# A change to a kernel

A Trainium2 kernel in raw Bass. Each change is traced through the code before it is run; then its result is given, and at the end why.

## The inputs

From the reference program:

~~~python
D_MODEL = 1024
BATCH = 1
SEQ = 512
DEPTH = 2
HEAD_DIM = 64
SSD_WIDTH = D_MODEL // 2
SSD_HEADS = SSD_WIDTH // HEAD_DIM
SSD_GROUPS = 2
SSD_STATE = 128
SSD_CONV = 4
SSD_CHUNK = 128
SSD_CONV_DIM = SSD_WIDTH + 2 * SSD_GROUPS * SSD_STATE
SB_WIDTH = D_MODEL // 4
SB_HEADS = SB_WIDTH // HEAD_DIM
SB_BLOCK = 128
NSA_WIDTH = D_MODEL // 4
NSA_HEADS = NSA_WIDTH // HEAD_DIM
CMP_LEN = 32
CMP_STRIDE = 16
SEL_BLOCK = 64
SEL_TOPK = 16
WINDOW = 512
NSA_QBLOCK = 128
FORCE_SCORE = 1e9
MIX_WIDTH = SSD_WIDTH + SB_WIDTH + NSA_WIDTH
ROT_DIM = HEAD_DIM // 4
ROPE_THETA = 500000.0
PEER_HEADS = 8
N_KEYS = 128
N_EXPERTS = N_KEYS * N_KEYS
PEER_TOPK = 16
PEER_QDIM = 256
PEER_TOKEN_BLOCK = 128
NORM_EPS = 1e-6
IN_SIZES = (SSD_WIDTH, SSD_CONV_DIM, SSD_HEADS, 3 * SB_WIDTH, NSA_WIDTH, 6 * HEAD_DIM, 3 * NSA_HEADS)
IN_DIM = sum(IN_SIZES)
IN_SPLITS = tuple(sum(IN_SIZES[:i + 1]) for i in range(len(IN_SIZES) - 1))
kernel_name = "hybrid_ssd_stickbreak_nsa_peer"
def setup_inputs(seed: int = 0) -> dict:
    key = jax.random.key(seed)
    ks = jax.random.split(key, 24)
    L, D = DEPTH, D_MODEL
    nrm = lambda k, shape, scale: jax.random.normal(k, shape, jnp.float32) * scale
    dt0 = jnp.exp(jax.random.uniform(ks[5], (L, SSD_HEADS), jnp.float32, math.log(1e-3), math.log(1e-1)))
    return {
        "x": nrm(ks[0], (BATCH, SEQ, D), 1.0),
        "norm1_w": 1.0 + nrm(ks[1], (L, D), 0.02),
        "w_in": nrm(ks[2], (L, D, IN_DIM), D ** -0.5),
        "conv_w": nrm(ks[3], (L, SSD_CONV, SSD_CONV_DIM), SSD_CONV ** -0.5),
        "conv_b": nrm(ks[4], (L, SSD_CONV_DIM), 0.02),
        "dt_bias": dt0 + jnp.log(-jnp.expm1(-dt0)),
        "a_log": jnp.log(jax.random.uniform(ks[6], (L, SSD_HEADS), jnp.float32, 1.0, 16.0)),
        "d_skip": 1.0 + nrm(ks[7], (L, SSD_HEADS), 0.02),
        "ssd_norm_w": 1.0 + nrm(ks[8], (L, SSD_WIDTH), 0.02),
        "sb_out_w": 1.0 + nrm(ks[9], (L, SB_WIDTH), 0.02),
        "nsa_q_norm_w": 1.0 + nrm(ks[10], (L, HEAD_DIM), 0.02),
        "nsa_k_norm_w": 1.0 + nrm(ks[11], (L, 3, HEAD_DIM), 0.02),
        "nsa_cmp_pos": nrm(ks[12], (L, 2, CMP_LEN, HEAD_DIM), 0.1),
        "nsa_cmp_w": nrm(ks[13], (L, 2, CMP_LEN * HEAD_DIM, HEAD_DIM), (CMP_LEN * HEAD_DIM) ** -0.5),
        "nsa_out_w": 1.0 + nrm(ks[14], (L, NSA_WIDTH), 0.02),
        "w_out": nrm(ks[15], (L, MIX_WIDTH, D), MIX_WIDTH ** -0.5),
        "norm2_w": 1.0 + nrm(ks[16], (L, D), 0.02),
        "peer_w_q": nrm(ks[17], (L, D, PEER_HEADS * PEER_QDIM), D ** -0.5),
        "peer_sub_keys": nrm(ks[18], (L, 2, N_KEYS, PEER_QDIM // 2), (PEER_QDIM // 2) ** -0.5),
        "peer_u": nrm(ks[19], (L, N_EXPERTS, D), D ** -0.5),
        "peer_v": nrm(ks[20], (L, N_EXPERTS, D), (PEER_HEADS * PEER_TOPK) ** -0.5),
    }
def setup_inputs(seed=0):
    import zlib
    import numpy as np
    out = dict(_drawn_inputs(seed))
    spreads = {}
    factors = {'conv_b': 2.833,
     'd_skip': 6.479,
     'ssd_norm_w': 3.981,
     'sb_out_w': 5.266,
     'nsa_q_norm_w': 5.759,
     'nsa_k_norm_w': 6.968,
     'nsa_out_w': 5.031,
     'norm2_w': 8.0}
    for name, (base, spread) in spreads.items():
        noise = np.random.default_rng([zlib.crc32(name.encode()), seed]).standard_normal(out[name].shape)
        drawn = base * np.exp(spread * noise) if base else spread * noise
        out[name] = __import__('jax').numpy.asarray(drawn.astype(out[name].dtype))
    for name, factor in factors.items():
        out[name] = (out[name] * factor).astype(out[name].dtype)
    return out
~~~

## The kernel

This version passes the check below. Parts that the changes do not touch are left out, as marked.

~~~python
from contextlib import ExitStack
import numpy as np
import concourse.bass as bass
from concourse import mybir
DEPTH, SEQ, D, P = 2, 512, 1024, 128
BLOCKS = SEQ // P
KT = D // P
HD = 64
SSD_W, SSD_H, SSD_N, TAPS = 512, 8, 128, 4
SB_H, NSA_H = 4, 4
CMP_LEN, CMP_STRIDE, CMP_PAD = 32, 16, 32
PEER_H, TOPK, KEYS = 8, 16, 128
EXPERTS = KEYS * KEYS
SLOTS = PEER_H * TOPK
# ... lines 15 to 19 left out
VBW = 256 + 2 * HD + 12 + 8
S_XS, S_B, S_C, S_Z, S_SBQ, S_SBK, S_VB, S_NA, S_CMP, S_OUT, S_Q = 0, 2, 3, 4, 6, 7, 8, 10, 12, 13, 17
W_SLOTS = 25
W_RING = 3
PAIRS = BLOCKS // 2
STEPS = DEPTH * PAIRS
# ... lines 26 to 37 stand in the diff
    for name, piece in pieces.items():
        piece = np.asarray(piece, np.float32)
        table[name] = (at, at + piece.shape[-1])
        at += piece.shape[-1]
        parts.append(piece)
    return np.ascontiguousarray(np.concatenate(parts, -1))
def constants():
    i = np.arange(P)
    row, col = i[:, None], i[None, :]
    last = np.arange(CMP_PAD) * CMP_STRIDE + CMP_LEN - 1
    token = np.arange(SEQ).reshape(BLOCKS, P).T
    visible = np.broadcast_to(last[None, None, None, :] <= token[:, :, None, None], (P, BLOCKS, NSA_H, CMP_PAD)).reshape(P, -1)
    inv = np.float32(500000.0) ** (-np.arange(0, 16, 2, dtype=np.float32) / np.float32(16))
    angle = (np.arange(SEQ, dtype=np.float32)[:, None] * inv[None, :]).astype(np.float32)
    rope = np.concatenate([np.cos(angle), np.sin(angle)], 1).reshape(BLOCKS, P, 16)
    return packed({
# ... lines 54 to 56 left out
        "ones": np.ones((P, 1)),
        "neg_ones": -np.ones((P, 1)),
        "later": np.where(row > col, NEG, 0.0),
        "stay": row < col,
        "stay_neg": np.where(row < col, 0.0, NEG),
        "causal_neg": np.where(col <= row, 0.0, NEG),
        "iota": np.broadcast_to(i[:TOPK], (P, TOPK)),
        "cmp_neg": np.where(visible, 0.0, NEG),
        "cmp_any": token >= CMP_LEN - 1,
        "neg_half": np.full((P, 1), -0.5),
        "head_of": (row // CMP_PAD) == np.arange(NSA_H)[None, :],
# ... lines 68 to 71 left out
def parameters(a):
    out = []
    for l in range(DEPTH):
        wide = lambda v: np.broadcast_to(v.reshape(1, -1), (P, v.size))
        k = a["nsa_k_norm_w"][l]
        out.append(packed({
            "conv_w": a["conv_w"][l].reshape(TAPS, KT, P).transpose(2, 1, 0).reshape(P, -1),
            "conv_b": by_dim(a["conv_b"][l]),
            "pos": np.concatenate([a["nsa_cmp_pos"][l, 1].T, a["nsa_cmp_pos"][l, 0].T], 0),
            "keys": a["peer_sub_keys"][l].transpose(2, 0, 1).reshape(P, -1),
            "n1w": by_dim(a["norm1_w"][l]),
            "catw": by_dim(np.concatenate([a["ssd_norm_w"][l], a["sb_out_w"][l], a["nsa_out_w"][l]])),
            "n2w": by_dim(a["norm2_w"][l]),
            "n2w_wide": wide(a["norm2_w"][l]),
            "dtb": wide(a["dt_bias"][l]), "alog": wide(a["a_log"][l]), "dskip": wide(a["d_skip"][l]),
            "qkw": wide(np.concatenate([k[0], k[1], k[2]] + [a["nsa_q_norm_w"][l]] * NSA_H)),
        }, PARAM))
    return np.stack(out)
def weight_slots(a):
    out = np.zeros((DEPTH, W_SLOTS, P, KT, 256), np.float32)
    for l in range(DEPTH):
        w = a["w_in"][l].reshape(KT, P, -1).transpose(1, 0, 2)
        cut = lambda lo, n: w[:, :, lo:lo + n]
        out[l, S_XS], out[l, S_XS + 1] = cut(XS0, 256), cut(XS0 + 256, 256)
        out[l, S_B], out[l, S_C] = cut(BM0, 256), cut(CM0, 256)
# ... lines 97 to 99 left out
        out[l, S_VB + 1, :, :, 0:VBW - 256] = np.concatenate([cut(VS, HD), cut(VW, HD), cut(GATE0, 12), cut(DT0, 8)], 2)
        out[l, S_NA] = np.concatenate([cut(VC, HD), cut(KC, HD), cut(KS, HD), cut(KW, HD)], 2)
        out[l, S_NA + 1] = cut(NQ0, 256)
        cw = a["nsa_cmp_w"][l].reshape(2, CMP_LEN, HD, HD).transpose(0, 2, 1, 3).reshape(2, HD, -1)
        out[l, S_CMP] = np.concatenate([cw[1], cw[0]], 0).reshape(P, KT, 256)
# ... lines 105 to 112 left out
SLOT_END += [f"q{2 * h + 1}" for h in range(PEER_H)]
def phases():
    head = [("n1a", 0, .3), ("n1b", 0, 0), ("n1c", 0, .3), ("n1t0", 1.8, 0), ("n1t1", 1.8, 0), ("n1e0", 0, 1.3), ("n1e1", 0, 1.3)]
    for j in range(18):
        head.append((f"u{j}", 3.45, 0))
        if 2 <= j < 10:
            head.append((f"cv{j - 2}", 0, 1.5))
        if 3 <= j < 11:
            head.append((f"cs{j - 3}", 0, 0))
# ... lines 122 to 124 left out
    cost = dict(u=(3, 0), sz=(1.2, 0), sr=(4, 0), so=(1.2, 0), sp=(0, 1.6), dt=(0, .6), xt=(.8, 0), np=(0, 1.8), dl=(1.8, 0), cb=(.5, 0),
                dm=(0, 1.3), nt=(.6, 0), yp=(3.5, 0), ya=(0, 1.2), ys=(0, 1.3))
    middle = [(x, *cost.get(x[0] if x[0] == "u" else x[:2], (0, 0))) for x in order.split()]
    cmp_ = [("cz", 0, 1.2)] + [(f"cm{i}", 1.7, 0) for i in range(4)]
    cmp_ += [("cr", 0, .5), ("ct", .3, 0), ("k0", 0, 1), ("k1", 0, 0), ("k2", 0, .8), ("kt", .2, 0), ("ke", 0, 0), ("cs", 1, 0), ("cx0", 0, .9),
             ("ca", 0, 0), ("cx1", 0, 1.2), ("cp", .3, 0), ("ce", 0, 0), ("oc", .9, 0), ("og", 0, .7)]
    att = [(f"t{k}", 2.5 if k < 8 else 3.5, .7) for k in range(ATT + 5)]
    att[13:13] = [("nc0", 0, 2), ("nd0", 0, 0), ("nr0", 0, 0), ("ng0", 0, 0)]
    att += [("nc1", 0, 2), ("nd1", 0, 0), ("nr1", 0, 0), ("ng1", 0, 0)]
    tail = [("mt0", 1.8, 0), ("mt1", 1.8, 0), ("me0", 0, 1.3), ("me1", 0, 1.3)]
# ... lines 135 to 147 stand in the diff
           g_sub=1, g_exp=1, gate=1, idx=1, h2=2)
def trunk(nc, x_dram, const_dram, param_dram, w_dram, u_dram, v_dram, out_dram):
    fp32, u32 = mybir.dt.float32, mybir.dt.uint32
    ALU, ACT, AX = mybir.AluOpType, mybir.ActivationFunctionType, mybir.AxisListType
    V, S, T, G = nc.vector, nc.scalar, nc.tensor, nc.gpsimd
    ctx = ExitStack()
    with ctx:
        def sb(name, shape, dt=fp32):
            return ctx.enter_context(nc.sbuf_tensor(name, shape, dt))
        consts = sb("consts", [P, max(hi for _, hi in CONST.values())])
        params = sb("params", [P, max(hi for _, hi in PARAM.values())])
        def const(name):
            lo, hi = CONST[name]
            return consts[:, lo:hi]
        def param(name):
            lo, hi = PARAM[name]
            return params[:, lo:hi]
        ident, iota16 = const("ident"), const("iota")
        X = sb("X", [P, BLOCKS, D])
# ... lines 167 to 175 stand in the diff
        sbkT, sbv = sb("sbkT", [P, 2, SEQ]), sb("sbv", [P, BLOCKS, 256])
        nkT, vsw = sb("nkT", [P, 2, SEQ]), sb("vsw", [P, BLOCKS, P])
        kcvcT = sb("kcvcT", [P, SEQ + CMP_STRIDE])
        state, tail = sb("state", [P, SSD_W]), sb("tail", [P, KT, TAPS - 1])
        sm = {n: sb("sm_" + n, [P, c]) for n, c in dict(
            ss1=2, rs1=2, ss5=2, rs5=2, ss2=2, rs2=2, ss3=2, rs3=2, ss4=2, rs4=2, ssq=12, rsq=12, ssc=1, rsc=1,
            dtp=16, dta=16, dt=16, ea=8, dtA=16, acs=48, nacs=16, ed=48, sg=24, mx=16, nm=16, sums=16, coef=16,
            cm=8, csum=8, crec=8, gsum=16, grec=16).items()}
        si, ch = sb("si", [P, 2, 2, 2, TOPK], u32), sb("ch", [P, 2, 2, 2, TOPK], u32)
        ci = sb("ci", [P, 2, 2, TOPK], u32)
        at = [0]
        sizes = dict(xin=KT * (PAIR + TAPS - 1), xbc=2048, zs=1024, sbqT=512, nA=1024, gd=40, nqT=512, xs_tm=1024, b_tm=512, decay=1024,
                     mix=2048, stick=896 * 3, tmp_y=512)
        arena = sb("arena", [P, sum(sizes.values())])
        lo_of = {}
        for name, n in sizes.items():
            lo_of[name] = at[0]
            at[0] += n
        def part(name, n, skip=0):
            lo = lo_of[name] + skip
            assert lo + n <= at[0]
            return arena[:, lo:lo + n]
        pairs = lambda ap: ap.rearrange("p (b d) -> p b d", b=2)
        xin = part("xin", sizes["xin"]).rearrange("p (i t) -> p i t", i=KT)
        x_dt, x_dec = pairs(part("xin", 1024)), pairs(part("xin", 1024, 1024))
        xbc = part("xbc", 2048).rearrange("p (i t) -> p i t", i=KT)
        zs = pairs(part("zs", 1024))
        sbqT = part("sbqT", 512).rearrange("p (a t) -> p a t", a=2)
        nA = pairs(part("nA", 1024))
        gd = pairs(part("gd", 40))
        nqT = part("nqT", 512).rearrange("p (a t) -> p a t", a=2)
        xs_tm = pairs(part("xs_tm", 1024))
        b_tm = part("b_tm", 512).rearrange("p (b g n) -> p b g n", b=2, g=2)
        decay = part("decay", 1024)
        nsq = part("xs_tm", 768).rearrange("p (b h d) -> p b h d", b=2, h=6)
        rt = part("tmp_y", 448).rearrange("p (n b h d) -> p n b h d", n=4, b=2, h=7)
        twice = HT[:, 0:2].rearrange("p a t -> p (a t)").rearrange("p (b c d) -> p b c d", b=2, c=2)
        mix = pairs(part("mix", 2048))
        tmp_y = part("tmp_y", 512)
        plus = [part("stick", 896, 896 * n) for n in range(2)]
        wT = part("stick", 896, 1792)
        probs = [part("stick", 512, 512 * n) for n in range(2)]
        probsT = [part("stick", 512, 1024 + 512 * n) for n in range(2)]
        tmp_o, junk_o = part("stick", 512, 2048), part("tmp_y", 512)
        cmp_z = part("xbc", 1024).rearrange("p (j c) -> p j c", j=CMP_LEN)
        rep, v_bd = part("xbc", 256, 1024), part("xbc", 256, 1280)
        kn, kbd, k2, kn2 = (part("xbc", n, 1536 + o) for n, o in ((HD, 0), (HD, 64), (128, 128), (HD, 256)))
# ... lines 223 to 236 left out
        acc = ctx.enter_context(nc.psum_tensor("acc", [P, D], fp32))
# ... lines 238 to 240 left out
        def sig(name):
            if name not in sems:
                sems[name] = ctx.enter_context(nc.semaphore(name))
            return sems[name]
# ... lines 245 to 266 left out
        def made(ins, name):
            given[name] = given.get(name, 0) + 1
            return ins.then_inc(sig(name), 1)
        def nth(n, name, k):
            return n * PER[name] + k
        class InOrder:
# ... lines 273 to 278 left out
            def upto(self, n):
                self.eng.wait_ge(self.sem, n)
            def __call__(self, ins):
                self.upto(self.put(ins))
        class Phases:
            def __init__(self, tracks):
                self.tracks = [[t, next(t)] for t in tracks]
                self.done = 0
            def upto(self, last):
                while self.done <= last:
                    for track in self.tracks:
                        while track[1] == PHASES[self.done][0]:
                            track[1] = next(track[0], None)
                    self.done += 1
                if last == len(PHASES) - 1:
                    assert all(at is None for _, at in self.tracks), self.tracks
        def over(scalars, n):
            return scalars.unsqueeze(len(scalars.shape)).to_broadcast([*scalars.shape, n])
        blk = [slice(b * P, (b + 1) * P) for b in range(BLOCKS)]
        quarter = [slice(b * 256, (b + 1) * 256) for b in range(4)]
        def groups(p):
            out = []
            for lo in range(0, 2 * p + 2, 2):
                out.append([(lo, 0, PAIR), (lo + 1, PAIR, PAIR if lo < 2 * p else P)])
            return out
# ... lines 304 to 319 stand in the diff
            def cols(i):
                return w_ring[:, (n * W_SLOTS + i) % W_RING].rearrange("p (k n) -> p k n", k=KT)
            def wait_slot(i):
                at_n = n * W_SLOTS + i
                pe.wait_ge(sig(f"w_in{at_n % W_RING}"), 16 * (at_n // W_RING + 1))
            def turned(name, b, src, diagonals, done):
                for half in range(2):
                    out = take(pe, f"{n}.{name}{b}{half}", done + str(b))
                    for i in range(4):
# ... lines 329 to 332 left out
                        last = T.matmul(out[:, blk[i]], src[:, k * P:(k + 1) * P], dg[:, at_d + b], start=True, stop=True)
# ... lines 334 to 348 left out
            def head():
                for b in range(2):
# ... lines 351 to 354 left out
                    turned("h", b, X[:, 2 * p + b], lambda k: ("diag1", 0), "n1e")
                for j, (what, *at_u) in enumerate(UNITS):
# ... lines 357 to 363 left out
                    elif what == "sv":
                        tokens(f"sv{at_u[0]}", at_u[0], UNIT_SLOT[j], f"u{j + 1}")
                    elif what == "kv":
# ... lines 367 to 439 left out
            def stick_r():
                last_kb = 2 * p + 1
                wide = lambda kb: P if kb == last_kb else PAIR
# ... lines 443 to 490 left out
            def compressed():
                weights = w_ring[:, (n * W_SLOTS + S_CMP) % W_RING].rearrange("p (j e) -> p j e", j=CMP_LEN)
                for i in range(4):
# ... lines 494 to 497 left out
                    name, lo = (("ck", HD), ("cv", 0))[i // 2]
# ... lines 499 to 539 left out
            def attention():
                for k in range(ATT + 5):
# ... lines 542 to 559 left out
                    if 0 <= k - 5 < ATT:
                        j = k - 5
                        b, i = divmod(j, 2 * NSA_H)
                        if i == 0:
                            out_a = take(pe, f"{n}.at{b}", f"nc{b}", BANKS - 1)
                        wait_freed(pe, f"{n}.p{j}")
                        lo = HD * (i // NSA_H)
                        for kb in range(2 * p + b + 1):
                            last = T.matmul(out_a[:, i * HD:(i + 1) * HD], probsT[j % 2][:, blk[kb]], vsw[:, kb, lo:lo + HD],
                                            start=(kb == 0), stop=(kb == 2 * p + b))
                        made(last, "att_o")
            def out_():
# ... lines 572 to 574 left out
                for j in range(8):
                    yield f"o{j}"
                    q, b = divmod(j, 2)
# ... lines 578 to 581 left out
                for b in range(2):
                    yield f"n2t{b}"
                    turned("n", b, X[:, 2 * p + b], lambda k: ("diag5", 0), "n2e")
                for k in range(2 * PEER_H + 2):
# ... lines 586 to 590 left out
                    if k < 2 * PEER_H:
                        features("q", k, S_Q + k // 2, f"r{k + 1}")
                    if k >= 2:
# ... lines 594 to 596 left out
                        for b in range(2):
                            last = T.matmul(out[:, blk[b]], qT[m % 2][:, blk[b]], param("keys")[:, m % 2 * P:(m % 2 + 1) * P],
# ... lines 599 to 601 left out
        def tensor_program(pe):
            run = Phases(tensor_tracks(pe, 0))
            run.upto(len(PHASES) - 1)
            for s in range(GATHERS + LAG):
                n = s // PER_STEP + 1
                if s % PER_STEP == 0 and n < STEPS:
# ... lines 608 to 614 stand in the diff
                    pe.wait_ge(sig("diag"), i + 1)
                    pe.wait_ge(sig(f"v_in{t % V_RING}"), 16 * (t // V_RING + 1))
# ... lines 617 to 623 stand in the diff
        def scalar_tracks(act, n, chain):
            l, p = divmod(n, PAIRS)
            here = slice(p * PAIR, (p + 1) * PAIR)
            def copy(dst, src, **k):
                return S.activation(dst, src, ACT.Copy, **k)
            def squares(dst, src, name, b):
                return S.activation(dst, src, ACT.Square, accum_out=sm["ss" + name][:, b:b + 1])
            def diagonal(name, b, at_d):
                made(copy(dg[:, at_d + b], ident, scale=sm["rs" + name][:, b:b + 1]), "diag" + name)
            def head():
# ... lines 634 to 637 left out
                elif l:
                    act.wait_ge(sig("x_done"), 2 * (n - 1))
                else:
                    act.wait_ge(sig("x_in1"), 16)
                squares(mix[:, 0], X[:, 2 * p], "1", 0)
                made(squares(mix[:, 1], X[:, 2 * p + 1], "1", 1), "sq1")
# ... lines 644 to 647 left out
                for j, (what, *at_u) in enumerate(UNITS):
                    yield f"u{j + 1}"
                    if what == "f":
# ... lines 651 to 655 left out
                        elif m < 10:
                            freed(copy(sbqT[:, m - 8], bank[:, 0:PAIR], scale=SCALE), name)
                        else:
                            freed(copy(sbkT[:, m - 10, here], bank[:, 0:PAIR]), name)
                    elif what == "z":
# ... lines 661 to 664 left out
                    elif what == "sv":
# ... lines 666 to 668 left out
                    elif what == "kv":
# ... lines 670 to 679 left out
            def conv():
                for i in range(KT):
                    yield f"cs{i}"
                    if i == 0 and n == 0:
                        act.wait_ge(sig("params_in"), 16)
# ... lines 685 to 814 left out
            def out_():
                yield "n2a"
                for b in range(2):
                    for q in range(4):
                        wait_freed(act, f"{n}.o{q}{b}")
                    ins = squares(mix[:, b], X[:, 2 * p + b], "5", b)
                made(ins, "sq5")
                yield "n2c"
                act.wait_ge(sig("rs5"), nth(n, "rs5", 1))
                for b in range(2):
                    diagonal("5", b, 0)
                for k in range(1, 2 * PEER_H + 3):
                    yield f"r{k}"
                    if k - 1 < 2 * PEER_H:
# ... lines 829 to 843 left out
        def scalar_program(act):
            chain = InOrder(act, "scalar_chain")
            run = Phases(scalar_tracks(act, 0, chain))
            run.upto(len(PHASES) - 1)
            for s in range(GATHERS + LAG):
                n = s // PER_STEP + 1
                if s % PER_STEP == 0 and n < STEPS:
                    run = Phases(scalar_tracks(act, n, chain))
                if s % TOPK == 0 and 0 < s <= GATHERS:
                    act.wait_ge(sig("u_used"), s)
                    b, at_s = divmod(s - TOPK, SLOTS)
# ... lines 855 to 862 stand in the diff
                        act.wait_ge(sig("v_used"), i - DIAG_RING + 1)
                    b, at_t = divmod(t, SLOTS)
                    made(S.activation(diag[:, i % DIAG_RING], ident, ACT.Copy, scale=wgt[:, b % 2, at_t:at_t + 1]), "diag")
                if n < STEPS:
                    run.upto(phase_after(n, s))
        def vector_tracks(dve, n, chain):
            l, p = divmod(n, PAIRS)
            def tt(out, in0, in1, op=ALU.mult):
                return V.tensor_tensor(out, in0, in1, op)
            def evacuate(name, b, weight):
                for half in range(2):
                    bank = wait_full(dve, f"{n}.{name}{b}{half}")
                    freed(tt(HT[:, 4 * half:4 * half + 4, blk[b]], bank[:].rearrange("p (k t) -> p k t", k=4),
                             over(param(weight)[:, 4 * half:4 * half + 4], P)), f"{n}.{name}{b}{half}")
            def head():
                for b in range(2):
                    yield f"n1e{b}"
                    if b == 0:
                        dve.wait_ge(sig("params_in"), 16 * (l + 1))
                    evacuate("h", b, "n1w")
            def conv():
                for i in range(KT):
                    yield f"cv{i}"
                    tap = lambda t: param("conv_w")[:, i * TAPS + t:i * TAPS + t + 1]
# ... lines 887 to 889 left out
                    chain(V.tensor_scalar(xbc[:, i], xin[:, i, 0:PAIR], tap(0), None, ALU.mult))
                    for t in range(1, TAPS):
                        ins = V.scalar_tensor_tensor(xbc[:, i], xin[:, i, t:t + PAIR], tap(t), xbc[:, i], ALU.mult, ALU.add)
# ... lines 893 to 898 left out
            def ssd():
# ... lines 900 to 903 left out
                made(tt(by_b("dtp"), gd[:, :, 12:20], param("dtb").unsqueeze(1).to_broadcast([P, 2, SSD_H]), ALU.add), "dtp")
                yield "dt2"
                dve.wait_ge(sig("dt_log"), nth(n, "dt_log", 1))
                chain(V.scalar_tensor_tensor(sm["dt"][:], sm["dtp"][:], 0.0, sm["dta"][:], ALU.max, ALU.add))
                made(V.scalar_tensor_tensor(by_b("dtA"), by_b("dt"), -1.0, sm["ea"][:].unsqueeze(1).to_broadcast([P, 2, SSD_H]),
                                            ALU.mult, ALU.mult), "dtA")
# ... lines 910 to 918 left out
                for b in range(2):
# ... lines 920 to 929 left out
                    if p or b:
                        bank = wait_full(dve, f"{n}.yo{b}")
                        dve.wait_ge(sig("ed"), nth(n, "ed", 1))
                        chain(tt(y, y, wait_full(dve, f"{n}.yd{b}")[:], ALU.add))
# ... lines 934 to 936 left out
                    else:
                        freed(tt(y, wait_full(dve, f"{n}.yd{b}")[:], y, ALU.add), f"{n}.yd{b}")
# ... lines 939 to 994 left out
            def compressed():
# ... lines 996 to 1031 left out
                chain(V.tensor_reduce(sm["csum"][:], pc[:, :, 0:CMP_PAD - 1], AX.X, ALU.add))
# ... lines 1033 to 1042 left out
            def attention():
                for k in range(1, ATT + 1):
# ... lines 1045 to 1048 left out
                    chain(V.reduce_max(sm["mx"][:, j:j + 1], bank[:, 0:width], AX.X))
                    made(V.tensor_scalar(sm["nm"][:, j:j + 1], sm["mx"][:, j:j + 1], -1.0, None, ALU.mult), "row_max")
            def attended():
                for b in range(2):
# ... lines 1053 to 1059 left out
                    name = f"{n}.at{b}"
# ... lines 1061 to 1063 left out
                    chain(tt(tmp_o[:, 0:256], tmp_o[:, 0:256], nsa_o[:, b], ALU.add))
                    made(tt(mix[:, b, SSD_W + 256:], tmp_o[:, 0:256], tmp_o[:, 256:512], ALU.add), "nsa_y")
            def out_():
# ... lines 1067 to 1069 left out
                for j in range(8):
                    yield f"o{j + 1}"
                    q, b = divmod(j, 2)
                    bank = wait_full(dve, f"{n}.o{q}{b}")
                    xq = X[:, 2 * p + b, quarter[q]]
                    freed(tt(xq, bank[:, 0:256], xq, ALU.add), f"{n}.o{q}{b}")
                for b in range(2):
# ... lines 1077 to 1083 stand in the diff
                    picks[i] += 1
                def last(i):
                    dve.wait_ge(sig(f"pick{i}"), picks[i])
                def other(count):
                    for _ in range(count):
                        if others:
                            others.pop(0)()
                for i, (src, work, values, indices) in enumerate(rows):
                    step(i, V.max(values[:, 0:8], src))
                other(2)
# ... lines 1094 to 1108 stand in the diff
                other(len(others))
                for i in range(len(rows)):
                    last(i)
            def decoded(h, b):
                at_n = h % 2
                e = [eq[half].rearrange("p (s k) -> p s k", k=TOPK) for half in range(2)]
                marks = {}
                def same(half):
                    marks[half] = chain.put(tt(e[half], over(chf[:, at_n, half, b], TOPK),
                                               iota16.unsqueeze(1).to_broadcast([P, TOPK, TOPK]), ALU.is_equal))
                def chosen(half):
                    chain.upto(marks[half])
                    marks[half] = chain.put(tt(e[half], e[half], sif[:, at_n, half, b].unsqueeze(1).to_broadcast([P, TOPK, TOPK])))
                def fold(half):
                    chain.upto(marks[half])
                    marks[half] = chain.put(V.tensor_reduce(picked[:, half, b, h * TOPK:(h + 1) * TOPK], e[half], AX.X, ALU.add))
                return [lambda: same(0), lambda: same(1), lambda: chosen(0), lambda: chosen(1), lambda: fold(0), lambda: fold(1)]
            def route():
                for k in range(4, 23):
                    yield f"r{k}"
                    rows = []
                    m, c = k - 4, k - 6
                    if m < 2 * PEER_H:
                        h, half = divmod(m, 2)
                        wait_freed(dve, f"{n}.sc{m}")
                        for b in range(2):
                            rows.append((sc_s[m % 2][:, b], sc_w[:, b], sv[:, h % 2, half, b], si[:, h % 2, half, b]))
                    if 0 <= c < 2 * PEER_H:
                        h, b = divmod(c, 2)
# ... lines 1138 to 1144 stand in the diff
                        dve.wait_ge(sig("top"), nth(n, "top", m + 1))
                    if 0 <= c < 2 * PEER_H:
                        h, b = divmod(c, 2)
                        V.tensor_scalar(ch[:, h % 2, 0, b], ci[:, h % 2, b], 4, None, ALU.logical_shift_right)
                        chain(V.tensor_scalar(ch[:, h % 2, 1, b], ci[:, h % 2, b], TOPK - 1, None, ALU.bitwise_and))
                        chain(V.tensor_copy(chf[:, h % 2, :, b], ch[:, h % 2, :, b]))
                yield "g0"
                g3 = g[:, n % 2].rearrange("p (b h k) -> p b h k", b=2, h=PEER_H)
                chain.upto(chain.n)
                made(tt(g3, cv, cv[:, :, :, 0:1].to_broadcast([P, 2, PEER_H, TOPK]), ALU.subtract), "g_sub")
                chain(V.scalar_tensor_tensor(picked[:, 1], picked[:, 0], float(KEYS), picked[:, 1], ALU.mult, ALU.add))
                made(V.tensor_scalar(idx[:, n % 2], picked[:, 1].rearrange("p b s -> p (b s)"), float(l * EXPERTS), None, ALU.add), "idx")
# ... lines 1157 to 1159 left out
                chain(V.tensor_reduce(gsum, g3, AX.X, ALU.add))
                chain(V.reciprocal(sm["grec"][:], sm["gsum"][:]))
                made(tt(g3, g3, over(sm["grec"][:].rearrange("p (b h) -> p b h", b=2), TOPK)), "gate")
            return [head(), conv(), ssd(), stick(), keys(), compressed(), attention(), attended(), out_(), route()]
        vector_picks = [0] * 3
        def vector_program(dve):
            chain = InOrder(dve, "vector_chain")
            run = Phases(vector_tracks(dve, 0, chain))
            run.upto(len(PHASES) - 1)
            for s in range(GATHERS + LAG):
                n = s // PER_STEP + 1
# ... lines 1171 to 1192 stand in the diff
                    b, at_s = divmod(head * TOPK, SLOTS)
                    dve.wait_ge(sig("gelu"), head + 1)
                    at_g = b % 2 * SLOTS + at_s
                    made(V.tensor_tensor(wgt[:, b % 2, at_s:at_s + TOPK], gel[:, b % 2, at_s:at_s + TOPK],
# ... lines 1197 to 1217 stand in the diff
            l, p = divmod(n, PAIRS)
            heads = lambda t: t.rearrange("p (h d) -> p h d", d=HD)
            def rstd(name, width, at_c=slice(None)):
                out = sm["rs" + name][:, at_c]
                chain(G.tensor_scalar(out, sm["ss" + name][:, at_c], 1.0 / width, EPS, ALU.mult, ALU.add))
                made(G.tensor_tensor(out, out, const("neg_half").to_broadcast([P, out.shape[1]]), ALU.pow), "rs" + name)
            def all_():
# ... lines 1225 to 1229 left out
                rstd("1", D)
                if p:
                    made(G.tensor_copy(xin[:, :, 0:TAPS - 1], tail[:]), "carry")
                else:
                    made(G.memset(xin[:, :, 0:TAPS - 1], 0.0), "carry")
                if p == 0:
                    yield "xt0"
                    wait_freed(pool, f"{n}.f7")
                    chain(G.tensor_copy(tail[:], xin[:, :, PAIR:PAIR + TAPS - 1]))
                for b in range(2):
                    yield f"xp{b}"
                    if b == 0:
                        pool.wait_ge(sig("conv"), nth(n, "conv", 8))
                        pool.wait_ge(sig("params_in"), 16 * (l + 1))
                        pool.wait_ge(sig("ed"), nth(n, "ed", 1))
                    wait_freed(pool, f"{n}.xt{b}")
                    made(G.tensor_tensor(heads(x_dt[:, b]), heads(xs_tm[:, b]), over(sm["dt"][:, 8 * b:8 * b + 8], HD), ALU.mult), "x_dt")
                    made(G.tensor_tensor(heads(mix[:, b, 0:SSD_W]), heads(xs_tm[:, b]), over(param("dskip"), HD), ALU.mult), "xskip")
                    pool.wait_ge(sig("x_dt"), nth(n, "x_dt", b + 1))
                    made(G.tensor_tensor(heads(x_dec[:, b]), heads(x_dt[:, b]), over(sm["ed"][:, 32 + 8 * b:40 + 8 * b], HD), ALU.mult), "x_dec")
# ... lines 1250 to 1261 left out
            def attended():
# ... lines 1263 to 1268 left out
                rstd("5", D)
            return [all_(), norms(), attended()]
        def pool_program(pool):
            chain = InOrder(pool, "pool_chain")
            run = Phases(pool_tracks(pool, 0, chain))
            run.upto(len(PHASES) - 1)
            for s in range(GATHERS + LAG):
                n = s // PER_STEP + 1
                if s % PER_STEP == 0 and n < STEPS:
                    run = Phases(pool_tracks(pool, n, chain))
                if s < GATHERS:
                    if s % PER_STEP == 0:
                        pool.wait_ge(sig("idx"), n)
                    if s >= U_RING:
                        pool.wait_ge(sig("u_used"), s - U_RING + 1)
                    at_s = s % PER_STEP
                    pool.indirect_dma_start(
                        out=u_rows[:, s % U_RING, :], out_offset=None, in_=u_dram,
                        in_offset=bass.IndirectOffsetOnAxis(ap=idx[:, (n - 1) % 2, at_s:at_s + 1], axis=0),
                    ).then_inc(sig(f"u_in{s % U_RING}"), 16)
                t = s - LAG
# ... lines 1290 to 1296 stand in the diff
                    at_t = t % PER_STEP
                    pool.indirect_dma_start(
                        out=v_rows[:, t % V_RING, :], out_offset=None, in_=v_dram,
# ... lines 1300 to 1306 stand in the diff
            sy.dma_start(consts[:], const_dram).then_inc(sig("consts_in"), 16)
            for n in range(STEPS):
# ... lines 1309 to 1315 stand in the diff
                    if at_n >= W_RING:
                        m, j = divmod(at_n - W_RING, W_SLOTS)
                        wait_full(sy, f"{m}.{SLOT_END[j]}")
                    sy.dma_start(w_ring[:, at_n % W_RING], w_dram[n // PAIRS, i]).then_inc(sig(f"w_in{at_n % W_RING}"), 16)
                    if n == 0 and i == 8:
                        sy.dma_start(X[:, 2:4], xb[:, 2:4]).then_inc(sig("x_in1"), 16)
            ob = out_dram.rearrange("o (b p) d -> (o p) b d", p=P)
            for b in range(BLOCKS):
                sy.wait_ge(sig("x_done"), BLOCKS * (DEPTH - 1) + b + 1)
                sy.dma_start(ob[:, b:b + 1], X[:, b:b + 1]).then_inc(sig(f"out{b}"), 16)
            for b in range(BLOCKS):
                sy.wait_ge(sig(f"out{b}"), 16)
        with nc.Block() as block:
            @block.tensor
            def _(pe):
                tensor_program(pe)
            @block.scalar
            def _(act):
                scalar_program(act)
            @block.vector
            def _(dve):
                vector_program(dve)
            @block.gpsimd
            def _(pool):
                pool_program(pool)
            @block.sync
            def _(sy):
                sync_program(sy)
        for name, count in PER.items():
            assert given.get(name) == STEPS * count, (name, given.get(name), count)
def kernel(**inputs):
    import concourse.bacc as bacc
    from concourse.bass_utils import run_bass_kernel_spmd as run
    a = {name: np.ascontiguousarray(v) for name, v in inputs.items()}
    arrays = {"in_x": a["x"], "constants": constants(), "parameters": parameters(a), "weights": weight_slots(a),
              "expert_u": a["peer_u"].reshape(DEPTH * EXPERTS, D), "expert_v": a["peer_v"].reshape(DEPTH * EXPERTS, D)}
    nc = bacc.Bacc("TRN2", target_bir_lowering=False, num_devices=1)
    drams = [nc.dram_tensor(name, t.shape, mybir.dt.float32, kind="ExternalInput").ap() for name, t in arrays.items()]
    out = nc.dram_tensor("out", (1, SEQ, D), mybir.dt.float32, kind="ExternalOutput").ap()
    trunk(nc, *drams, out)
    r = run(nc, [arrays], core_ids=[0])
    return r.results[0]["out"]
~~~

## The check

Each version is built for the chip and then run in the instruction-level simulator with its race detector on. The run must end, and the outputs must be finite and agree with the reference within bounds. A version can fail by a data race, a semaphore race, a deadlock, NaN or inf, wrong values, a read of memory that it has not written, or a refusal by the build. The simulator fills memory that was never written with NaN and refuses most reads of bytes that still belong to an earlier tile.

## Change 1, to the kernel above

~~~diff
--- before.py
+++ after.py
@@ -26,12 +26,17 @@
 PAIR = 2 * P
 PER_STEP = 2 * SLOTS
 GATHERS = STEPS * PER_STEP
-U_RING, V_RING, DIAG_RING = 5, 5, 3
-LAG = TOPK + 2
-V_SHARE = 4
-BY_VECTOR = [s % V_SHARE == V_SHARE - 1 for s in range(SLOTS)]
-FIRST_VECTOR = BY_VECTOR.index(True)
-LAST_TENSOR = max(s for s in range(SLOTS) if not BY_VECTOR[s])
+U_RING, V_RING, DIAG_RING = 6, 6, 5
+LAG = TOPK + 4
+DIAG_LEAD, POOL_LAG = 2, 4
+TRUNK_AT, ROUTE_AT, DONE_AT = LAG + 2, 146, PER_STEP - 3
+def of_vector(t):
+    step, slot = divmod(t, PER_STEP)
+    if step == STEPS - 1:
+        return t % 4 == 3
+    return t % 2 == 1 if TRUNK_AT <= slot + LAG < ROUTE_AT else t % 16 == 15
+BY_VECTOR = [of_vector(t) for t in range(GATHERS)]
+VECTOR_SUMS = [0, *(int(n) for n in np.cumsum(BY_VECTOR))]
 CONST, PARAM = {}, {}
 def packed(pieces, table):
     at, parts = 0, []
@@ -135,13 +140,22 @@
     for j in range(9):
         tail += [(f"o{j}", 3.45 * (j < 8), .4 * (j > 0))]
     tail += [("n2a", 0, 0), ("n2b", 0, 0), ("n2c", 0, 0), ("n2t0", 1.8, 0), ("n2t1", 1.8, 0), ("n2e0", 0, 1.3), ("n2e1", 0, 1.3)]
-    tail += [(f"r{k}", 3.9 if k < 16 else .3, 5.6 if k >= 4 else 0) for k in range(23)]
+    for k in range(23):
+        tail.append((f"r{k}", 3.9 if k < 16 else .3, 1.9 if k >= 4 else 0))
+        if k >= 4:
+            tail += [(f"r{k}b", 0, 2.2), (f"r{k}c", 0, 2.6)]
     tail += [("g0", 0, .4), ("g1", 0, 0), ("g2", 0, 1.2)]
     return head + middle + cmp_ + att + tail
 PHASES = phases()
 ORDER = {name: i for i, (name, *_) in enumerate(PHASES)}
 assert len(ORDER) == len(PHASES)
-WORK = np.cumsum([max(work) + .5 for _, *work in PHASES])
+def slots():
+    work = np.array([max(cost) + .5 for _, *cost in PHASES])
+    at, out = ORDER["r0"], []
+    for part, lo, hi in ((work[:at], TRUNK_AT, ROUTE_AT), (work[at:], ROUTE_AT, DONE_AT)):
+        out += list(lo + (np.cumsum(part) - part) / part.sum() * (hi - lo))
+    return np.array(out)
+SLOT_OF = slots()
 PER = dict(sq1=1, rs1=1, diag1=2, carry=1, conv=8, xbc=8, dtp=1, dt_log=1, dtA=1, acs=1, ed=1, sb_ln=4, softplus=4, x_dt=2, x_dec=2,
            xskip=2, y=2, sq2=1, sq3=1, rs2=1, rs3=1, diag2=2, diag3=2, sqq=1, rsq=1, sqc=1, rsc=1, roped=1, sgate=1, cmp_z=1, k2=1,
            cmp_e=1, cmp_p=1, row_max=16, att_o=16, nsa_y=2, sq4=2, rs4=2, diag4=2, sq5=1, rs5=1, diag5=2, top=16,
@@ -167,9 +181,9 @@
         w_ring = sb("w_ring", [P, W_RING, KT * 256])
         HT = sb("HT", [P, KT, PAIR])
         dg = sb("dg", [P, 8, P])
-        h2 = sb("h2", [P, 2, D])
+        h2 = sb("h2", [P, D])
         u_rows, v_rows = sb("u_rows", [P, U_RING, D]), sb("v_rows", [P, V_RING, D])
-        diag, acc_v = sb("diag", [P, DIAG_RING, P]), sb("acc_v", [P, D])
+        diag = sb("diag", [P, DIAG_RING, P])
         dots, gel, wgt = (sb(n, [P, 2, SLOTS]) for n in ("dots", "gel", "wgt"))
         idx = sb("idx", [P, 2, PER_STEP], u32)
         g = sb("g", [P, 2, PER_STEP])
@@ -304,16 +318,9 @@
         def col_of(kb):
             return kb // 2 * 512 + kb % 2 * PAIR
         def before(v):
-            whole, rest = divmod(v, SLOTS)
-            vector = whole * sum(BY_VECTOR) + sum(BY_VECTOR[:rest])
-            return v - vector, vector
+            return v - VECTOR_SUMS[v], VECTOR_SUMS[v]
         def phase_after(n, slot):
-            lo, hi = (n - 1) * PER_STEP + LAG + 2, n * PER_STEP - 3
-            if slot < lo:
-                return -1
-            if slot >= hi:
-                return len(PHASES) - 1
-            return int((WORK <= WORK[-1] * (slot - lo + 1) / (hi - lo)).sum()) - 1
+            return int((SLOT_OF <= slot - (n - 1) * PER_STEP).sum()) - 1
         def tensor_tracks(pe, n):
             l, p = divmod(n, PAIRS)
             here = [blk[2 * p + b] for b in range(2)]
@@ -608,7 +615,7 @@
                     run = Phases(tensor_tracks(pe, n))
                 t = s - LAG
                 at_t = t % SLOTS
-                if t >= 0 and not BY_VECTOR[at_t]:
+                if t >= 0 and not BY_VECTOR[t]:
                     i = before(t)[0]
                     if at_t == 0 and t:
                         pe.wait_ge(sig("x_done"), t // SLOTS)
@@ -617,7 +624,7 @@
                     for half in range(2):
                         at_h = slice(half * 512, (half + 1) * 512)
                         last = T.matmul(acc[:, at_h], diag[:, i % DIAG_RING], v_rows[:, t % V_RING, at_h],
-                                        start=(at_t == 0), stop=(at_t == LAST_TENSOR))
+                                        start=(at_t == 0), stop=(t == max(q for q in range(t - at_t, t - at_t + SLOTS) if not BY_VECTOR[q])))
                     made(last, "v_used")
                 if n < STEPS:
                     run.upto(phase_after(n, s))
@@ -855,8 +862,8 @@
                     if s > 2 * SLOTS:
                         act.wait_ge(sig("weights"), s // TOPK - 2 * PEER_H)
                     made(S.activation(gel[:, b % 2, at_s:at_s + TOPK], dots[:, b % 2, at_s:at_s + TOPK], ACT.Gelu), "gelu")
-                t = s - LAG
-                if t >= 0 and not BY_VECTOR[t % SLOTS]:
+                t = s - LAG + DIAG_LEAD
+                if 0 <= t < GATHERS and not BY_VECTOR[t]:
                     i = before(t)[0]
                     act.wait_ge(sig("weights"), t // TOPK + 1)
                     if i >= DIAG_RING:
@@ -1077,7 +1084,7 @@
                     yield f"n2e{b}"
                     evacuate("n", b, "n2w")
             picks = vector_picks
-            def top16(rows, others=()):
+            def top16(rows, others):
                 others = list(others)
                 def step(i, ins):
                     made(ins, f"pick{i}")
@@ -1094,15 +1101,16 @@
                 for i, (src, work, values, indices) in enumerate(rows):
                     last(i)
                     step(i, V.max_index(indices[:, 0:8], values[:, 0:8], src))
+                yield
+                for i, (src, work, values, indices) in enumerate(rows):
+                    last(i)
+                    step(i, V.match_replace(work, values[:, 0:8], src, -3.0e38))
                 other(1)
                 for i, (src, work, values, indices) in enumerate(rows):
                     last(i)
-                    step(i, V.match_replace(work, values[:, 0:8], src, -3.0e38))
-                other(2)
-                for i, (src, work, values, indices) in enumerate(rows):
-                    last(i)
                     step(i, V.max(values[:, 8:16], work))
-                other(2)
+                other(1)
+                yield
                 for i, (src, work, values, indices) in enumerate(rows):
                     last(i)
                     step(i, V.max_index(indices[:, 8:16], values[:, 8:16], work))
@@ -1138,7 +1146,12 @@
                         chain(tt(cand.rearrange("p (i j) -> p i j", i=TOPK), over(sv[:, h % 2, 0, b], TOPK),
                                  sv[:, h % 2, 1, b].unsqueeze(1).to_broadcast([P, TOPK, TOPK]), ALU.add))
                         rows.append((cand, cand_w, cv[:, b, h], ci[:, h % 2, b]))
-                    top16(rows, decoded(*divmod(c - 1, 2)) if 0 <= c - 1 < 2 * PEER_H else ())
+                    parts = top16(rows, decoded(*divmod(c - 1, 2)) if 0 <= c - 1 < 2 * PEER_H else ())
+                    next(parts)
+                    yield f"r{k}b"
+                    next(parts)
+                    yield f"r{k}c"
+                    next(parts, None)
                     if m < 2 * PEER_H:
                         h, half = divmod(m, 2)
                         made(V.tensor_copy(sif[:, h % 2, half], si[:, h % 2, half]), "top")
@@ -1171,22 +1184,21 @@
                 if s % PER_STEP == 0 and n < STEPS:
                     run = Phases(vector_tracks(dve, n, chain))
                 if s < GATHERS:
-                    if s % PER_STEP == 0:
+                    b, at_s = divmod(s, SLOTS)
+                    if at_s == 0:
                         m = n - 1
                         dve.wait_ge(sig("rs5"), nth(m, "rs5", 1))
                         dve.wait_ge(sig("gate"), nth(m, "gate", 1))
                         if s:
                             dve.wait_ge(sig("u_used"), s)
-                        for b in range(2):
-                            made(V.scalar_tensor_tensor(h2[:, b], X[:, m % PAIRS * 2 + b], sm["rs5"][:, b:b + 1], param("n2w_wide"),
-                                                        ALU.mult, ALU.mult), "h2")
-                        dve.wait_ge(sig("h2"), nth(m, "h2", 2))
-                    b, at_s = divmod(s, SLOTS)
+                        made(V.scalar_tensor_tensor(h2[:], X[:, b % BLOCKS], sm["rs5"][:, b % 2:b % 2 + 1], param("n2w_wide"),
+                                                    ALU.mult, ALU.mult), "h2")
+                        dve.wait_ge(sig("h2"), b + 1)
                     dve.wait_ge(sig(f"u_in{s % U_RING}"), 16 * (s // U_RING + 1))
                     if at_s == 0 and b >= 2:
                         dve.wait_ge(sig("gelu"), (b - 1) * PEER_H)
                     rows_u = u_rows[:, s % U_RING, :]
-                    made(V.tensor_tensor_reduce(out=rows_u, in0=rows_u, in1=h2[:, b % 2], scale=1.0, scalar=0.0, op0=ALU.mult,
+                    made(V.tensor_tensor_reduce(out=rows_u, in0=rows_u, in1=h2[:], scale=1.0, scalar=0.0, op0=ALU.mult,
                                                 op1=ALU.add, accum_out=dots[:, b % 2, at_s:at_s + 1]), "u_used")
                 if s % TOPK == 1 and TOPK < s < GATHERS + TOPK:
                     head = s // TOPK - 1
@@ -1197,21 +1209,18 @@
                                          g[:, b // 2 % 2, at_g:at_g + TOPK], ALU.mult), "weights")
                 t = s - LAG
                 b, at_t = divmod(t, SLOTS)
-                if t >= 0 and BY_VECTOR[at_t]:
+                Xb = X[:, b % BLOCKS]
+                if t >= 0 and BY_VECTOR[t]:
                     dve.wait_ge(sig(f"v_in{t % V_RING}"), 16 * (t // V_RING + 1))
                     dve.wait_ge(sig("weights"), t // TOPK + 1)
-                    i = before(t)[1]
-                    first = at_t == FIRST_VECTOR
-                    if not first:
-                        dve.wait_ge(sig("v_used_vector"), i)
-                    elif b:
-                        dve.wait_ge(sig("x_done"), b)
-                    made(V.scalar_tensor_tensor(acc_v[:], v_rows[:, t % V_RING, :], wgt[:, b % 2, at_t:at_t + 1],
-                                                X[:, b % BLOCKS] if first else acc_v[:], ALU.mult, ALU.add), "v_used_vector")
+                    if before(t)[1]:
+                        dve.wait_ge(sig("v_used_vector"), before(t)[1])
+                    made(V.scalar_tensor_tensor(Xb, v_rows[:, t % V_RING, :], wgt[:, b % 2, at_t:at_t + 1], Xb, ALU.mult, ALU.add),
+                         "v_used_vector")
                 if t >= 0 and at_t == SLOTS - 1:
                     dve.wait_ge(sig("v_used"), before(t + 1)[0])
                     dve.wait_ge(sig("v_used_vector"), before(t + 1)[1])
-                    made(V.tensor_tensor(X[:, b % BLOCKS], acc[:], acc_v[:], ALU.add), "x_done")
+                    made(V.tensor_tensor(Xb, acc[:], Xb, ALU.add), "x_done")
                 if n < STEPS:
                     run.upto(phase_after(n, s))
         def pool_tracks(pool, n, chain):
@@ -1290,7 +1299,7 @@
                 if t >= 0:
                     if t >= V_RING:
                         old = t - V_RING
-                        if BY_VECTOR[old % SLOTS]:
+                        if BY_VECTOR[old]:
                             pool.wait_ge(sig("v_used_vector"), before(old)[1] + 1)
                         else:
                             pool.wait_ge(sig("v_used"), before(old)[0] + 1)
@@ -1300,7 +1309,7 @@
                         in_offset=bass.IndirectOffsetOnAxis(ap=idx[:, t // PER_STEP % 2, at_t:at_t + 1], axis=0),
                     ).then_inc(sig(f"v_in{t % V_RING}"), 16)
                 if n < STEPS:
-                    run.upto(phase_after(n, s))
+                    run.upto(phase_after(n, s - POOL_LAG) if s % PER_STEP < PER_STEP - 1 else len(PHASES) - 1)
         def sync_program(sy):
             xb = x_dram.rearrange("o (b p) d -> (o p) b d", p=P)
             sy.dma_start(X[:, 0:2], xb[:, 0:2]).then_inc(sig("x_in0"), 16)
@@ -1309,7 +1318,7 @@
                 for i in range(W_SLOTS):
                     at_n = n * W_SLOTS + i
                     if n and i == 0 and n % PAIRS == 0:
-                        sy.wait_ge(sig("h2"), nth(n, "h2", 0))
+                        sy.wait_ge(sig("h2"), 2 * n)
                         sy.dma_start(params[:], param_dram[n // PAIRS]).then_inc(sig("params_in"), 16)
                     if n == 0 and i == 1:
                         sy.dma_start(params[:], param_dram[0]).then_inc(sig("params_in"), 16)
~~~

### Trace

1. Hunks in order.
- Constants: U_RING and V_RING go 5→6, DIAG_RING 3→5, LAG 18→20. DIAG_LEAD, POOL_LAG and TRUNK_AT=22, ROUTE_AT=146, DONE_AT=253 are new. BY_VECTOR is now per global t, with prefix sums VECTOR_SUMS.
- Phases: each r{k} with k>=4 gains r{k}b and r{k}c; SLOT_OF replaces WORK.
- Buffers: h2 shrinks to [P,D], acc_v goes, the rings grow.
- before and phase_after are rewritten.
- Tensor: BY_VECTOR[t], and a new stop index on PSUM acc.
- Scalar: diag is made two slots ahead.
- Vector: top16 becomes a generator; h2 is made once per block; products go into X directly; x_done adds acc and X.
- Pool: the vector/tensor test is by old; its trunk phases lag by 4.
- Sync: the params reload waits for h2 >= 2*n.

2. Space. The rings add 8 KiB per partition and diag 1 KiB; h2 and acc_v each give back 4 KiB. Net growth is 1 KiB. Lines are left out, so a total cannot be formed.

3. Split counts. GATHERS = 4*256 = 1024. `before(v)` indexes VECTOR_SUMS, which has 1025 entries, and the largest call is before(1024). For t=0, slot+LAG=20 < 22, so the rule is t%16==15 and tensor takes t=0. At t=3, slot+LAG=23, so the rule is t%2==1 and vector takes it. Every block starts at t%128==0, which no branch gives to vector, so `start=(at_t == 0)` is always issued. The stop expression finds the last tensor slot of the same block, at_t 126. These counts close.

4. Diag lead. At s=18 scalar handles t=0 and waits weights >= 1. Vector makes head 0 at s=17 (s%16==1, s>16), from gelu made by scalar at s=16. At s=34, t=16 waits weights 2, made at s=33. For i=5 scalar waits v_used >= 1, and tensor used i=0 at s=20. Scalar at s=24 holds t=6, while the fifth tensor item is well behind. No circular wait appears. On the final trips t reaches 1023 at s=1041, and the guard `t < GATHERS` stops the rest.

5. V ring reuse. Pool issues t at s=t+20 and waits for old=t-6, choosing the semaphore by BY_VECTOR[old] with before(old)+1. For t=9, old=3 is a vector item with before(3)[1]=0, so the wait is v_used_vector >= 1. The first vector product is indeed t=3. This matches.

6. In-place X. For block 0, h2 reads X[:,0] at s=0, and the first product writes X[:,0] at s=23, after vector has waited u_used at later blocks only. Is the h2 read finished by then? `dve.wait_ge(sig("h2"), b + 1)` at s=0 closes it. Consecutive products are ordered by v_used_vector. x_done waits for both counts before reading acc and Xb. The next acc start waits `x_done >= t//SLOTS`.

7. Single h2 buffer. At s=128 it is rewritten while dot 127 may be reading it; `if s: dve.wait_ge(sig("u_used"), s)` asks for 128 and closes it. sm rs5 column 1 is read at s=128, while the next trunk's rs5 follows its sq5, which follows out_ phases of vector. Those phases come after t, nc and mt phases, near slot 146. Whether they can precede s=128 does not matter for ordering within vector if they come later, and their place just before r0 suggests so. It is left as a small doubt.

8. top16 generator. The first next runs max and max_index, the second match_replace and the second max, the third max_index and the remaining others. Each row still has `last(i)` before the dependent instruction. The decoded steps keep their list order. The yields r{k}, r{k}b, r{k}c match the phases for k=4..22. `next(parts, None)` absorbs the end.

9. Parameters reload. The sync program at n=2, i=0 (n % PAIRS == 0) does `sy.wait_ge(sig("h2"), 2 * n)`, which is h2 >= 4, then starts the layer 1 params DMA giving params_in its second 16. Who makes h2 number 4? h2 is now made when at_s == 0: s=0 gives 1, s=128 gives 2, s=256 gives 3, s=384 gives 4. The old code made two at s=0 and two at s=256, so 4 came at s=256. The new value arrives 128 slots later.

10. When does vector need those params? Vector's step-2 tracks start at s=256, where n = 256//256+1 = 2. `run.upto(phase_after(2, s))` compares SLOT_OF with s-256. SLOT_OF[0]=22, so n1a opens at s=278. Phase n1e0 is sixth; the work before it is 0.8+0.5+0.8+2.3+2.3 = 6.7. The trunk work before r0 includes 18 u phases of 3.95 each, about 71, and much more, so n1e0's slot is below 22 + 6.7/71*124, about 34. It opens before s=290. The vector head there executes `dve.wait_ge(sig("params_in"), 16 * (l + 1))` with l=1: 32.

11. Can 32 be reached otherwise? The printed DMAs to params are the n==0, i==1 load and the n=2 reload. The first gives 16 only. Reload needs h2=4, which vector issues at s=384 in its own stream, after the wait near s=290. Vector waits on sync, and sync waits on an increment later in vector's program. No other increment of h2 is printed. The cycle holds on every schedule.

12. Would the first pair of steps reach this point? For n=1 the reload condition is false (1 % 2), and l=0 needs only params_in 16. The end check on counts gives h2 = 8 = 4*2, so the build's assertion does not object. The cycle crosses two engines through semaphores, so it would appear when run.

13. Remaining places. The sync program sits at n=2, i=0, so w_ring slots for step 2 are not loaded either, and tensor also stops at its u phases. Pool's flush at slot 255 uses len(PHASES)-1, so no track is left over. These do not change the order of faults.

14. Weighing. The rs5 column is a minor doubt. The params wait is certain: vector blocks near s=280 to 290 for params_in 32, sync blocks for h2 4, due at s=384. The forecast is a hang during the third trunk step, before any output is written.

Verdict before the run: it deadlocks (chance of passing: 3 in 100).

### Result

The version deadlocked.

~~~text
DeadlockException: Deadlock detected!
simulate(): machine quiescent with 6 timeline(s) still parked — deadlock:
  Core 0: DVE waits for SP, SP waits for DVE.
  Core 0: DVE is stuck at I-14724 (EventSemaphore, just before kernel.py:878): params_in (Sem143) is 16 and must be >= 32. SP I-27944 (DMACopy, kernel.py:1322) would add 16, but SP is stuck at it.
  Core 0: SP is stuck at I-27944 (DMACopy, kernel.py:1322): h2 (Sem183) is 3 and must be >= 4. DVE I-15434 (TensorScalarPtr, kernel.py:1194) would add 1, but comes 475 instructions after I-14724, where DVE is stuck; 4 more instructions would add to it.
  Core 0: ACT is stuck at I-8864 (Activation, kernel.py:635): bank0_full (Sem103) is 63 and must be >= 64. PE I-3026 (Matmult, kernel.py:347) would add 1, but comes 10 instructions after I-3016, where PE is stuck; 62 more instructions would add to it.
  Core 0: PL is stuck at I-21782 (RegisterMove, just before kernel.py:1294): u_used (Sem167) is 282 and must be >= 283. DVE I-28439 (ISA, kernel.py:1201) would add 1, but comes 6 instructions after I-14724, where DVE is stuck; 741 more instructions would add to it.
  Core 0: PE is stuck at I-3016 (EventSemaphore, just before kernel.py:347): bank3_free (Sem110) is 59 and must be >= 60. DVE I-14725 (TensorTensor, kernel.py:878) would add 1, but comes 1 instruction after I-14724, where DVE is stuck; 58 more instructions would add to it.
~~~

## Trying a fix

Steps 9 to 11 found this cycle: DVE lacks `params_in` 32, SP lacks `h2` 4, now made at s=384. Merely asking for 3 would overwrite `n2w_wide`, which that fourth product still reads. A repair must reload the other columns early and `n2w_wide` only after it, without new space.

~~~diff
--- before.py
+++ after.py
@@ -88,7 +88,7 @@
             "catw": by_dim(np.concatenate([a["ssd_norm_w"][l], a["sb_out_w"][l], a["nsa_out_w"][l]])),
             "n2w": by_dim(a["norm2_w"][l]),
-            "n2w_wide": wide(a["norm2_w"][l]),
             "dtb": wide(a["dt_bias"][l]), "alog": wide(a["a_log"][l]), "dskip": wide(a["d_skip"][l]),
             "qkw": wide(np.concatenate([k[0], k[1], k[2]] + [a["nsa_q_norm_w"][l]] * NSA_H)),
+            "n2w_wide": wide(a["norm2_w"][l]),
         }, PARAM))
     return np.stack(out)
@@ -1188,4 +1188,5 @@
                     if at_s == 0:
                         m = n - 1
+                        dve.wait_ge(sig("params_in"), 16 * (2 * (m // PAIRS) + 1))
                         dve.wait_ge(sig("rs5"), nth(m, "rs5", 1))
                         dve.wait_ge(sig("gate"), nth(m, "gate", 1))
@@ -1319,6 +1320,11 @@
                     at_n = n * W_SLOTS + i
                     if n and i == 0 and n % PAIRS == 0:
-                        sy.wait_ge(sig("h2"), 2 * n)
-                        sy.dma_start(params[:], param_dram[n // PAIRS]).then_inc(sig("params_in"), 16)
+                        sy.wait_ge(sig("h2"), 2 * n - 1)
+                        lo = PARAM["n2w_wide"][0]
+                        sy.dma_start(params[:, 0:lo], param_dram[n // PAIRS, :, 0:lo]).then_inc(sig("params_in"), 16)
+                    if n > PAIRS and i == 0 and n % PAIRS == 1:
+                        sy.wait_ge(sig("h2"), 2 * (n - 1))
+                        lo, hi = PARAM["n2w_wide"]
+                        sy.dma_start(params[:, lo:hi], param_dram[n // PAIRS, :, lo:hi]).then_inc(sig("params_in"), 16)
                     if n == 0 and i == 1:
                         sy.dma_start(params[:], param_dram[0]).then_inc(sig("params_in"), 16)
~~~

The third `h2` comes at s=256, after the gate of trunk 1, so the early reload no longer waits on step 2. The wide columns follow in sync's n=3, after `h2` 4, and vector asks for `params_in` 48 at s=512. Sync reaches n=3 from step 2's query phases, so no new cycle appears. No memory or semaphore is added. Remaining risks are left-out readers of `params` and a hidden fault in later steps, such as the `rs5` column; its rewrite falls near slot 142, after 128. Chance of passing: 80 in 100.

The patched version passed the check.

The pass confirms that the reload in two parts breaks the cycle and runs to agreeing outputs; it was not run on a chip. The patch cures the fault, keeps the single `h2` and adds no buffer. It is one repair and not the only one, as "must" suggested: a second copy of the wide columns would also break the cycle, if there is room for it. The wide columns are fetched only at sync's n=3, later than their last read requires. The forecast's slot 142 for the `rs5` rewrite is a guess that includes left-out phase costs; no run measured it.

## Why change 1 failed

The deciding rule comes from the code: a wait never passes when its increment sits, in another engine's stream, behind a wait that itself needs what the first wait holds back. The passing kernel used the same threshold, `nth(n, "h2", 0)`, but vector made increments three and four together at s=256, ahead of the trunk phases of that step. A chip would hang too (not run); the Trainium skill's page on debugging hangs lists unsatisfiable semaphore waits as a cause.

The trace in hindsight. The verdict was right, and steps 9, 10 and 11, which decide it, hold. Step 4 is loose: at s=24 the scalar engine's t=6 is itself the fifth tensor item (i=4), so nothing is "well behind"; i=5 is t=8, reached at s=26. Step 13 is loose about the tensor engine: it points to unloaded weights, while the message holds PE at bank3_free, behind lines left out. Step 7 left a doubt on rs5 column 1, read at s=128. The failing run went past the first such read and rewrite, which both fall in the first 256 slots, and its message reports only the deadlock. The patched version keeps that single h2 and the same read, and passed the simulator. Step 10's figure is a bound, not an exact slot.

To carry over. When a change spreads increments of a semaphore over later iterations, find every wait on a fixed count of it in other engines and check that the incrementing engine does not itself wait, earlier in its stream, on what that wait releases, directly or through another engine. A buffer reload guarded by its last reader needs that reader to come before the first user of the new contents.
